# A change to a kernel

A Trainium2 kernel in Tile for eight cores. Each change is traced through the code before it is run; then its result is given, and at the end why.

## The inputs

From the reference program:

~~~python
D_MODEL = 1024
BATCH = 1
SEQ = 256
DEPTH = 1
D_MIX = D_MODEL
N_MIXERS = 4
GROUP_W = D_MIX // N_MIXERS
CONF_KERNEL = 31
CONF_GROUPS = 4
GN_EPS = 1e-5
SCONV_KERNEL = 3
ATT_HEADS = 4
HEAD_DIM = GROUP_W // ATT_HEADS
MOBA_BLOCK = 256
MOBA_TOP_K = 3
Q_BLOCK = 128
LRU_BLOCKS = 4
LRU_BLOCK_W = GROUP_W // LRU_BLOCKS
LRU_CONV = 4
LRU_C = 8.0
D_FF = 4 * D_MODEL
RMS_EPS = 1e-6
CONF_COLS = 2 * GROUP_W
SC_COLS = 3 * GROUP_W
ATT_COLS = 3 * GROUP_W
LRU_COLS = 2 * GROUP_W
IN_COLS = CONF_COLS + SC_COLS + ATT_COLS + LRU_COLS
kernel_name = "hybrid_parallel_groups_moba_rglru_conv"
_drawn_inputs = setup_float32
def setup_float32(seed: int = 0) -> dict:
    key = jax.random.key(0)
    ks = jax.random.split(key, 24)
    f32 = jnp.float32
    def nrm(k, shape, scale):
        return jax.random.normal(k, shape, f32) * scale
    def gain(k, shape):
        return 1.0 + 0.05 * jax.random.normal(k, shape, f32)
    u = jax.random.uniform(ks[20], (DEPTH, GROUP_W), f32, 0.9, 0.999)
    base = u ** (1.0 / LRU_C)
    lru_lam = jnp.log(base) - jnp.log1p(-base)
    return {
        "x": jax.random.normal(ks[0], (BATCH, SEQ, D_MODEL), f32),
        "pre_mix_g": gain(ks[1], (DEPTH, D_MODEL)),
        "w_in": nrm(ks[2], (DEPTH, D_MODEL, IN_COLS), D_MODEL ** -0.5),
        "conf_dw_w": nrm(ks[3], (DEPTH, CONF_KERNEL, GROUP_W), CONF_KERNEL ** -0.5),
        "conf_dw_b": nrm(ks[4], (DEPTH, GROUP_W), 0.02),
        "conf_gn_g": gain(ks[5], (DEPTH, GROUP_W)),
        "conf_gn_b": nrm(ks[6], (DEPTH, GROUP_W), 0.02),
        "sconv_w": nrm(ks[7], (DEPTH, SCONV_KERNEL, GROUP_W), SCONV_KERNEL ** -0.5),
        "lru_conv_w": nrm(ks[8], (DEPTH, LRU_CONV, GROUP_W), LRU_CONV ** -0.5),
        "lru_conv_b": nrm(ks[9], (DEPTH, GROUP_W), 0.02),
        "lru_wa": nrm(ks[10], (DEPTH, LRU_BLOCKS, LRU_BLOCK_W, LRU_BLOCK_W), LRU_BLOCK_W ** -0.5),
        "lru_ba": nrm(ks[11], (DEPTH, GROUP_W), 0.02),
        "lru_wx": nrm(ks[12], (DEPTH, LRU_BLOCKS, LRU_BLOCK_W, LRU_BLOCK_W), LRU_BLOCK_W ** -0.5),
        "lru_bx": nrm(ks[13], (DEPTH, GROUP_W), 0.02),
        "lru_lam": lru_lam,
        "w_out": nrm(ks[14], (DEPTH, D_MIX, D_MODEL), D_MIX ** -0.5),
        "post_mix_g": gain(ks[15], (DEPTH, D_MODEL)),
        "pre_mlp_g": gain(ks[16], (DEPTH, D_MODEL)),
        "mlp_w1": nrm(ks[17], (DEPTH, D_MODEL, D_FF), D_MODEL ** -0.5),
        "mlp_w2": nrm(ks[18], (DEPTH, D_FF, D_MODEL), D_FF ** -0.5),
        "post_mlp_g": gain(ks[19], (DEPTH, D_MODEL)),
    }
def setup_float32(seed=0):
    import zlib
    import numpy as np
    out = dict(_drawn_inputs(seed))
    spreads = {}
    factors = {'conf_dw_b': 3.614, 'conf_gn_b': 7.267, 'lru_ba': 59.076, 'lru_bx': 35.296}
    for name, (base, spread) in spreads.items():
        noise = np.random.default_rng([zlib.crc32(name.encode()), seed]).standard_normal(out[name].shape)
        drawn = base * np.exp(spread * noise) if base else spread * noise
        out[name] = __import__('jax').numpy.asarray(drawn.astype(out[name].dtype))
    for name, factor in factors.items():
        out[name] = (out[name] * factor).astype(out[name].dtype)
    return out
def setup_inputs():
    return {k: jnp.asarray(v).astype(jnp.bfloat16) for k, v in setup_float32(0).items()}
~~~

## The kernel

This version passes the check below.

~~~python
import concourse.bass as bass
from concourse import mybir
from concourse.libnrt import ArmIdentity, PhysicalAddress
from concourse.replica_groups import get_dma_mask_from_physical, logical_to_physical_core_id
E = mybir.EngineType
AF = mybir.ActivationFunctionType
OP = mybir.AluOpType
AX = mybir.AxisListType
BF = mybir.dt.bfloat16
F32 = mybir.dt.float32
GROUPS = [list(range(8))]
_RANK = [ArmIdentity(k, n=128).logical % 8 for k in range(128)]
ALIKE = [x for x in range(1, 128) if all(_RANK[k] == _RANK[k ^ x] for k in range(128))]
ARM_ENGINES = [E.PE, E.DVE, E.Activation, E.Pool, E.SP]
NEG = -1.0e30
LN1P = [.9999964239, -.4998741238, .3317990258, -.2407338084, .1676540711, -.0953293897, .0360884937, -.0064535442]
def input_shard_spec():
    a8 = ("core_a", "core_b", "hbm")
    g4 = ("core_a", "core_b")
    vec = (None, g4)
    return {
        "conf_dw_w": (None, None, g4), "conf_dw_b": vec, "conf_gn_g": vec, "conf_gn_b": vec,
        "sconv_w": (None, None, g4), "lru_conv_w": (None, None, g4), "lru_conv_b": vec,
        "lru_wa": (None, g4, None, None), "lru_ba": vec, "lru_wx": (None, g4, None, None),
        "lru_bx": vec, "lru_lam": vec,
        "mlp_w1": (None, None, a8), "mlp_w2": (None, a8, None),
    }
def kernel(tc, ins, outs):
    nc = tc.nc
    V, S, P, T, SY = nc.vector, nc.scalar, nc.gpsimd, nc.tensor, nc.sync
    x = ins["x"][0]
    w_in = ins["w_in"][0]
    with tc.sbuf_pool(name="sb", bufs=1) as sb, tc.psum_pool(name="ps", bufs=1) as pp:
        def st(name, shape, dt=BF):
            return sb.tile(shape, dt, name=name)
        bank = [pp.tile([128, 512], F32, name=f"bank{i}") for i in range(8)]
        def pbf(i):
            return bank[i][:].bitcast(BF)
        xt = st("xt", [128, 2, 1024])
        wt = st("wt", [128, 8, 320])
        wo = st("wo", [128, 8, 1024])
        w1 = st("w1", [128, 8, 512])
        w2 = st("w2", [128, 4, 1024])
        hT = st("hT", [128, 8, 256])
        sqj = st("sqj", [128, 1024])
        sqk = st("sqk", [128, 1024])
        ident = st("ident", [128, 128])
        ones = st("ones", [128, 256])
        tri = st("tri", [128, 128])
        rows = st("rows", [8, 128])
        gcol = st("gcol", [128, 8], F32)
        ss = st("ss", [128, 2], F32)
        mhalf = st("mhalf", [128, 2], F32)
        ss2 = st("ss2", [128, 2], F32)
        rst = st("rst", [128, 2], F32)
        diag = st("diag", [128, 2, 128])
        rbc = st("rbc", [128, 256], F32)
        y = st("y", [128, 256])
        yr = st("yr", [128, 8, 32])
        xres = st("xres", [128, 256])
        xg = st("xg", [128, 256])
        gpm = st("gpm", [128, 256], F32)
        gpl = st("gpl", [128, 256], F32)
        gpo = st("gpo", [128, 256], F32)
        gp2 = st("gp2", [128, 256], F32)
        gall = st("gall", [4, 3, 256])
        gsel = st("gsel", [4, 128])
        msel = st("msel", [128, 32], F32)
        bsel = st("bsel", [128, 128])
        rsel = st("rsel", [128, 2, 32])
        epsn = st("epsn", [128, 1], F32)
        crow = st("crow", [64, 64])
        crov = st("crov", [8, 64])
        crol = st("crol", [8, 64])
        vcol = st("vcol", [128, 16], F32)
        cbias = st("cbias", [128, 1])
        bcg = st("bcg", [128, 1], F32)
        bcol = st("bcol", [128, 1], F32)
        zf = st("zf", [128, 128], F32)
        cp = st("cp", [128, 128], F32)
        crs = st("crs", [8, 64])
        coef = st("coef", [64, 8], F32)
        rstb = st("rstb", [128, 2])
        grb = st("grb", [128, 2])
        lamc = st("lamc", [64, 1])
        ln_ = st("ln_", [64, 8], F32)
        ccol = st("ccol", [128, 64], F32)
        ctap = st("ctap", [128, 32])
        cmat = st("cmat", [128, 64])
        hsel = st("hsel", [128, 2])
        lconv = st("lconv", [128, 16, 64])
        sdiag = st("sdiag", [128, 3, 64])
        ua = st("ua", [128, 256])
        ub = st("ub", [128, 256])
        uc = st("uc", [128, 256])
        zb = st("zb", [128, 288])
        th = st("th", [128, 256])
        sq = st("sq", [128, 128])
        bc = st("bc", [128, 4], F32)
        gv = st("gv", [128, 2], F32)
        gr = st("gr", [128, 2], F32)
        f0 = st("f0", [128, 128], F32)
        f1 = st("f1", [128, 128], F32)
        f2 = st("f2", [128, 128], F32)
        f3 = st("f3", [128, 128], F32)
        f4 = st("f4", [128, 128], F32)
        f5 = st("f5", [128, 128], F32)
        h0 = st("h0", [128, 128], F32)
        hc = st("hc", [128, 1], F32)
        tr = st("tr", [128, 128])
        ti = st("ti", [128, 128])
        xc = st("xc", [128, 128])
        gs = st("gs", [128, 128])
        g1 = st("g1", [128, 128])
        g2 = st("g2", [128, 128])
        g3 = st("g3", [128, 128])
        gg = st("gg", [128, 128])
        wld = st("wld", [64, 2, 64])
        wab = st("wab", [128, 2, 128])
        qa = st("qa", [128, 256])
        ka = st("ka", [128, 256])
        pe_ = st("pexp", [128, 384])
        pt = st("ptT", [128, 384])
        vv = st("vv", [128, 2, 64])
        nm = st("nm", [128, 2], F32)
        sm = st("sm", [128, 2], F32)
        rsm = st("rsm", [128, 2], F32)
        est = st("est", [64, 4], F32)
        sp = st("sp", [128, 4], F32)
        rsl = st("rsl", [128, 2, 32])
        dmy = st("dmy", [128, 2], F32)
        def warm(n, w=256):
            for _ in range(n):
                T.matmul(bank[7][:, 0:w], lhsT=ones[:, 0:128], rhs=ones[:, 0:w], start=True, stop=True)
        with tc.manual_schedule(engines={E.PE, E.DVE, E.Activation, E.Pool, E.SP}):
            V.memset(dmy[:], 1.0)
            V.memset(crow[:], 0.0)
            V.memset(ones[:], 1.0)
            V.memset(crov[:], 0.0)
            V.memset(crol[:], 0.0)
            V.memset(crs[:], 0.0)
            for i in range(8):
                V.memset(coef[:, 4 * (i % 2) + i // 2:4 * (i % 2) + i // 2 + 1], 4.0 * LN1P[i])
            V.memset(epsn[:], 1e-6)
            V.memset(mhalf[:], -0.5)
            V.memset(zb[:], 0.0)
            SY.dma_start(out=xt[:, 0, :], in_=x[0:128, :])
            S.dma_start(out=xt[:, 1, :], in_=x[128:256, :])
            S.activation(dmy[:, 0:1], dmy[:, 0:1], AF.Exp)
            S.dma_start(out=rows[:], in_=ins["pre_mix_g"][0].rearrange("(k p) -> k p", p=128))
            S.dma_start(out=crow[0:31, :], in_=ins["conf_dw_w"][0])
            S.dma_start(out=crow[32:36, :], in_=ins["lru_conv_w"][0])
            pid = SY.partition_id()
            wk = w_in.rearrange("(k p) f -> p k f", p=128)
            wtv = wt[:].rearrange("p k (i f) -> p k i f", i=5)
            base = (pid // 2) * 64
            kd = pid % 2
            first = base + kd * 2048
            second = base + 768 + (1 - kd) * 512
            third = base + 512 + (1 - kd) * 1280
            for i, off in enumerate((first, first + 256, second, second + 256)):
                SY.dma_start(out=wtv[:, :, i], in_=wk[:, :, bass.ds(off, 64)])
            SY.dma_start(out=wld[:, 0, :], in_=ins["lru_wa"][0, 0])
            SY.dma_start(out=wld[:, 1, :], in_=ins["lru_wx"][0, 0])
            SY.dma_start(out=wtv[:, :, 4], in_=wk[:, :, bass.ds(third, 64)])
            P.affine_select(out=ident[:], in_=ones[:, 0:128], pattern=[[-1, 128]], compare_op=OP.is_equal,
                            fill=0.0, base=0, channel_multiplier=1)
            P.dma_start(out=lamc[:], in_=ins["lru_lam"][0].unsqueeze(1))
            P.dma_start(out=crs[0:3, :], in_=ins["sconv_w"][0])
            for i, (dst, nme) in enumerate([(crol, "lru_conv_b"), (crol, "lru_ba"), (crol, "lru_bx"),
                                            (crov, "conf_dw_b"), (crov, "conf_gn_g"), (crov, "conf_gn_b")]):
                P.dma_start(out=dst[i % 3:i % 3 + 1, :], in_=ins[nme][:, :])
            wov = ins["w_out"][0].rearrange("(i g c) d -> i c g d", i=4, g=4)
            wod = wo[:].rearrange("p (g s) d -> p s g d", s=2)
            small = []
            for i, nme in enumerate(["post_mix_g", "pre_mlp_g", "post_mlp_g"]):
                small.append((gall[:, i, :], ins[nme][0].rearrange("(j f) -> j f", j=4)))
            for g_ in range(0, 4, 2):
                for s_, m_, i_ in ((0, 0, 0), (0, 1, 2), (1, 0, 3), (1, 1, 1)):
                    SY.dma_start(out=wod[64 * m_:64 * m_ + 64, s_, g_:g_ + 2], in_=wov[i_, :, g_:g_ + 2])
                    if small:
                        dst, src = small.pop(0)
                        SY.dma_start(out=dst, in_=src)
            w1v = ins["mlp_w1"][0].rearrange("(k p) f -> p k f", p=128)
            w2v = ins["mlp_w2"][0].rearrange("(k p) f -> p k f", p=128)
            for j in range(4):
                V.tensor_copy(gsel[:, 32 * j:32 * j + 32], ident[0:4, j:j + 1].to_broadcast([4, 32]))
            warm(10)
            first_exchange = tc.collective(replica_groups=GROUPS, shared_outs=[yr[:]], sems=1)
            cc = first_exchange.__enter__()
            for aid in tc.SwitchCoreId([E.PE, E.DVE, E.Activation, E.Pool], n=128, alike=ALIKE):
                r = aid.logical % 8
                g, kind = r // 2, r % 2
                def vcols(src):
                    for hh in range(2):
                        T.transpose(pbf(6)[hh * 64:hh * 64 + 64, 512:520], src[:], ident[0:8, 0:8])
                def vcopy():
                    V.tensor_copy(vcol[:, 0:8], pbf(6)[:, 512:520])
                V.memset(rsl[:], 0.0)
                for t in range(2):
                    V.tensor_copy(rsl[:, t, 16 * t:16 * t + 16], ident[:, 16 * r:16 * r + 16])
                if kind == 0:
                    V.memset(cmat[:], -1.0 / 64)
                    V.memset(hsel[:], 0.0)
                    V.memset(cbias[:], 0.0)
                    V.memset(ctap[:], 0.0)
                    V.memset(hsel[0:64, 0:1], 1.0 / 64)
                    V.memset(hsel[64:128, 1:2], 1.0 / 64)
                    V.tensor_tensor(cmat[0:64, :], cmat[0:64, :], ident[0:64, 0:64], op=OP.add)
                    V.tensor_tensor(cmat[64:128, :], cmat[64:128, :], ident[64:128, 64:128], op=OP.add)
                else:
                    V.memset(wab[:], 0.0)
                    V.memset(zf[:], 0.0)
                for t in range(2):
                    V.scalar_tensor_tensor(sqk[:, 0:512], xt[:, t, 0:512], 1.0, xt[:, t, 0:512], op0=OP.mult, op1=OP.mult,
                                           accum_out=ss[:, t:t + 1])
                    S.activation(sqj[:, 0:512], xt[:, t, 512:1024], AF.Square, accum_out=ss2[:, t:t + 1])
                hb = [(0, k) for k in range(4)] + [(1, k) for k in range(3)] + [(4, 0)]
                for t in range(2):
                    for k in range(8):
                        if t == 1 and k == 0:
                            T.transpose(pbf(5)[:, 0:8], rows[:], ident[0:8, 0:8])
                        b, o = hb[k][0], hb[k][1] * 256
                        T.transpose(pbf(b)[:, o + t * 128:o + t * 128 + 128], xt[:, t, k * 128:(k + 1) * 128], ident[:])
                if kind == 1:
                    S.activation(ln_[:, 0:1], lamc[:], AF.Abs)
                    S.activation(ln_[:, 1:2], ln_[:, 0:1], AF.Exp, scale=-1.0)
                V.tensor_copy(gcol[:], pbf(5)[:, 0:8])
                V.tensor_tensor(ss[:], ss[:], ss2[:], op=OP.add)
                def dve_ht(k):
                    b, o = hb[k][0], hb[k][1] * 256
                    V.tensor_scalar(hT[:, k, :], pbf(b)[:, o:o + 256], gcol[:, k:k + 1], None, op0=OP.mult)
                dve_ht(0)
                V.tensor_scalar(rst[:], ss[:], 1.0 / 1024, 1e-6, op0=OP.mult, op1=OP.add)
                P.tensor_tensor(rstb[:], rst[:], mhalf[:], op=OP.pow)
                for k in (1, 2, 3, 7):
                    dve_ht(k)
                for k in (4, 5, 6):
                    S.activation(hT[:, k, :], pbf(1)[:, (k - 4) * 256:(k - 4) * 256 + 256], AF.Copy, scale=gcol[:, k:k + 1])
                if kind == 0:
                    P.memset(tri[:], 0.0)
                    P.affine_select(out=tri[:], in_=tri[:], pattern=[[-1, 128]], compare_op=OP.is_ge,
                                    fill=NEG, base=0, channel_multiplier=1)
                    P.memset(qa[64:65, :], 2.0 ** (-2.0 * (g + 1)))
                    P.iota(ka[64:65, :], pattern=[[1, 256]], base=0, channel_multiplier=0,
                           allow_small_or_imprecise_dtypes=True)
                else:
                    P.tensor_tensor(ln_[:, 2:3], ln_[:, 1:2], ln_[:, 1:2], op=OP.mult)
                    P.tensor_scalar(est[:, 0:4], coef[:, 4:8], ln_[:, 1:2], None, op0=OP.mult)
                    P.tensor_tensor(est[:, 0:4], est[:, 0:4], coef[:, 0:4], op=OP.add)
                    P.tensor_scalar(ln_[:, 3:4], lamc[:], -4.0, 0.0, op0=OP.mult, op1=OP.max)
                    for a_ in (2, 1, 0):
                        P.tensor_scalar(est[:, a_:a_ + 1], est[:, a_ + 1:a_ + 2], ln_[:, 2:3], est[:, a_:a_ + 1],
                                        op0=OP.mult, op1=OP.add)
                    for hh in range(2):
                        P.tensor_scalar(sp[hh * 64:hh * 64 + 64, 0:1], est[:, 0:1], ln_[:, 1:2], ln_[:, 3:4],
                                        op0=OP.mult, op1=OP.add)
                for hh in range(2):
                    T.transpose(pbf(6)[hh * 64:hh * 64 + 64, 0:64], crow[:], ident[0:64, 0:64])
                for j in range(4):
                    for t in range(2):
                        T.matmul(bank[7][32 * j:32 * j + 32, 256:512], lhsT=rsl[:, t, :],
                                 rhs=xt[:, t, 256 * j:256 * j + 256], start=t == 0, stop=t == 1,
                                 tile_position=(0, 32 * j))
                psA, psB = bank[2][:, 0:256], bank[3][:, 0:256]
                V.tensor_copy(ccol[:], pbf(6)[:, 0:64])
                for i, k in enumerate((0, 1, 4, 2, 3, 5, 7, 6)):
                    T.matmul(psA, lhsT=wt[:, k, 0:128], rhs=hT[:, k, :], start=i == 0, stop=i == 7)
                    if i == 4:
                        for t in range(2):
                            T.matmul(bank[5][:, t * 128:t * 128 + 128], lhsT=rstb[:, t:t + 1].to_broadcast([128, 128]),
                                     rhs=ident[:], start=True, stop=True)
                S.copy(rbc[:], bank[5][:, 0:256])
                S.copy(xres[:], bank[7][:, 256:512])
                vcols(crov if kind == 0 else crol)
                def gains(b):
                    for (bk, o), i, dst in zip(b, range(3), (gpm, gpl, gpo)):
                        T.matmul(bank[bk][:, o:o + 256], lhsT=gsel[:], rhs=gall[:, i, :], start=True, stop=True)
                    for (bk, o), i, dst in zip(b, range(3), (gpm, gpl, gpo)):
                        S.copy(dst[:], bank[bk][:, o:o + 256])
                if kind == 0:
                    V.tensor_scalar(ctap[0:64, 0:31], ccol[0:64, 0:31], 0.5, None, op0=OP.mult)
                    V.tensor_scalar(ctap[64:128, 0:30], ccol[64:128, 1:31], 0.5, None, op0=OP.mult)
                    tapv = ctap[:].rearrange("p (i two) -> p i two", two=2)
                    def taps(eng, a_, n_):
                        eng.tensor_tensor(lconv[:, a_:a_ + n_, :], cmat[:].unsqueeze(1).to_broadcast([128, n_, 64]),
                                          tapv[:, a_:a_ + n_, 0:1].to_broadcast([128, n_, 64]), op=OP.mult)
                    taps(P, 4, 6)
                    taps(P, 10, 6)
                    V.tensor_tensor(ua[:], psA, rbc[:], op=OP.mult)
                    taps(V, 0, 4)
                    S.activation(th[0:64, :], ua[64:128, :], AF.Tanh, scale=0.5)
                    for k in range(8):
                        T.matmul(psB, lhsT=wt[:, k, 128:256], rhs=hT[:, k, :], start=k == 0, stop=k == 7)
                    vcopy()
                    V.scalar_tensor_tensor(zb[0:64, 30:286], th[0:64, :], 1.0, ua[0:64, :], op0=OP.add, op1=OP.mult)
                    V.tensor_copy(zb[64:128, 29:285], zb[0:64, 30:286])
                    V.scalar_tensor_tensor(qa[0:64, :], psB[0:64, :], 0.125, rbc[0:64, :], op0=OP.mult, op1=OP.mult)
                    V.tensor_tensor(ka[0:64, :], psB[64:128, :], rbc[64:128, :], op=OP.mult)
                    V.tensor_copy(cbias[0:64, :], vcol[0:64, 0:1])
                    V.tensor_scalar(bc[:, 1:3], vcol[:, 1:3], 0.5, None, op0=OP.mult)
                    V.tensor_copy(rst[:], rstb[:])
                    psc = bank[0][:, 0:128]
                    s0, s1 = bank[1][:, 0:128], bank[2][:, 0:256]
                    for i in range(16):
                        for hh in range(2):
                            T.matmul(bank[0][hh * 64:hh * 64 + 64, 0:128], lhsT=lconv[:, i, :],
                                     rhs=zb[:, 2 * i + 128 * hh:2 * i + 128 * hh + 128], start=i == 0, stop=i == 15)
                        if i == 11:
                            for hh in range(2):
                                T.matmul(bank[5][hh * 64:hh * 64 + 64, 310:311], lhsT=cmat[:], rhs=cbias[:],
                                         start=True, stop=True)
                        if i == 10:
                            T.matmul(s0, lhsT=qa[0:65, 0:128], rhs=ka[0:65, 0:128], start=True, stop=False)
                            T.matmul(s0, lhsT=ident[:], rhs=tri[:], start=False, stop=True)
                            T.matmul(s1, lhsT=qa[0:65, 128:256], rhs=ka[0:65, :], start=True, stop=False)
                            T.matmul(bank[2][:, 128:256], lhsT=ident[:], rhs=tri[:], start=False, stop=True)
                    def values(t):
                        for k in range(8):
                            T.matmul(bank[4][:, t * 64:t * 64 + 64], lhsT=hT[:, k, t * 128:t * 128 + 128],
                                     rhs=wt[:, k, 256:320], start=k == 0, stop=k == 7)
                    values(0)
                    V.tensor_reduce(nm[:, 0:1], s0, axis=AX.X, op=OP.max, negate=True)
                    V.tensor_copy(bcol[:], bank[5][:, 310:311])
                    V.tensor_reduce(nm[:, 1:2], s1, axis=AX.X, op=OP.max, negate=True)
                    V.tensor_tensor(bcg[:], bcol[:], bc[:, 1:2], op=OP.mult)
                    S.activation(pe_[:, 0:128], s0, AF.Exp, bias=nm[:, 0:1], accum_out=sm[:, 0:1])
                    S.activation(sq[:], psc, AF.Square, bias=bcol[:])
                    S.activation(pe_[:, 128:384], s1, AF.Exp, bias=nm[:, 1:2], accum_out=sm[:, 1:2])
                    S.activation(f1[:], psc, AF.Identity, scale=bc[:, 1:2], bias=bcg[:])
                    V.reciprocal(rsm[:, 0:1], sm[:, 0:1])
                    V.tensor_scalar(diag[:, 0, :], ident[:], rsm[:, 0:1], None, op0=OP.mult)
                    T.matmul(bank[5][:, 300:302], lhsT=sq[:], rhs=hsel[:], start=True, stop=True)
                    values(1)
                    V.tensor_scalar(gv[:], bank[5][:, 300:302], 1e-5, None, op0=OP.add)
                    P.tensor_tensor(grb[:], gv[:], mhalf[:], op=OP.pow)
                    warm(1)
                    V.reciprocal(rsm[:, 1:2], sm[:, 1:2])
                    V.tensor_scalar(diag[:, 1, :], ident[:], rsm[:, 1:2], None, op0=OP.mult)
                    for t in range(3):
                        T.matmul(bank[2][:, t * 128:t * 128 + 128], lhsT=pe_[:, t * 128:t * 128 + 128],
                                 rhs=diag[:, (t + 1) // 2, :], start=True, stop=True)
                    for hh in range(2):
                        T.matmul(bank[5][hh * 64:hh * 64 + 64, 0:128], lhsT=grb[:, hh:hh + 1].to_broadcast([128, 64]),
                                 rhs=ident[:], start=True, stop=True)
                    for t in range(2):
                        V.tensor_scalar(vv[:, t, :], bank[4][:, t * 64:t * 64 + 64], rst[:, t:t + 1], None, op0=OP.mult)
                    V.tensor_tensor(f2[:], f1[:], bank[5][:, 0:128], op=OP.mult)
                    S.copy(pt[:], bank[2][:, 0:384])
                    V.tensor_scalar(f4[:], f2[:], bc[:, 2:3], None, op0=OP.add)
                    pso = bank[3][64:128, 0:256]
                    warm(2)
                    T.matmul(pso, lhsT=vv[:, 0, :], rhs=pt[:, 0:256], start=True, stop=False)
                    T.matmul(bank[3][64:128, 128:256], lhsT=vv[:, 1, :], rhs=pt[:, 256:384], start=False, stop=True)
                    S.activation(f3[:], f2[:], AF.Tanh, bias=bc[:, 2:3])
                    S.copy(y[64:128, :], pso)
                    for hh in range(2):
                        q = slice(hh * 64, hh * 64 + 64)
                        V.scalar_tensor_tensor(y[0:64, hh * 128:hh * 128 + 128], f3[q, :], 1.0, f4[q, :],
                                               op0=OP.add, op1=OP.mult)
                    V.tensor_copy(w1[0:64, 0, 0:1], ident[0:64, 0:1])
                    gains(((0, 0), (1, 0), (6, 0)))
                    S.activation(dmy[:, 1:2], dmy[:, 1:2], AF.Abs_reciprocal_sqrt)
                else:
                    for i in range(2):
                        V.tensor_scalar(lconv[0:64, i, :], ident[0:64, 0:64], ccol[0:64, 32 + 2 * i:33 + 2 * i],
                                        None, op0=OP.mult)
                        V.tensor_scalar(lconv[64:128, i, :], ident[64:128, 64:128], ccol[64:128, 33 + 2 * i:34 + 2 * i],
                                        None, op0=OP.mult)
                    vcopy()
                    V.tensor_tensor(zb[0:64, 3:259], psA[0:64, :], rbc[0:64, :], op=OP.mult)
                    T.transpose(pbf(5)[64:128, 600:608], crs[:], ident[0:8, 0:8])
                    V.tensor_copy(vcol[64:128, 8:16], pbf(5)[64:128, 600:608])
                    V.tensor_copy(zb[64:128, 2:258], zb[0:64, 3:259])
                    for i in range(2):
                        S.activation(sdiag[64:128, i, :], ident[64:128, 64:128], AF.Copy, scale=vcol[64:128, 8 + i:9 + i])
                    for k in range(4):
                        T.matmul(psB, lhsT=wt[:, k, 128:256], rhs=hT[:, k, :], start=k == 0, stop=k == 7)
                    for hh in range(2):
                        for i in range(2):
                            T.matmul(bank[6][hh * 64:hh * 64 + 64, 128:256], lhsT=lconv[:, i, :],
                                     rhs=zb[:, 2 * i + 128 * hh:2 * i + 128 * hh + 128], start=i == 0, stop=i == 1)
                    S.activation(xc[:], bank[6][:, 128:256], AF.Identity, bias=vcol[:, 0:1])
                    V.tensor_scalar(bc[:, 0:2], vcol[:, 1:3], 0.5, None, op0=OP.mult)
                    for hh in range(2):
                        q = slice(hh * 64, hh * 64 + 64)
                        V.tensor_copy(wab[q, :, q], wld[:])
                    for hh in range(2):
                        V.tensor_tensor(gs[hh * 64:hh * 64 + 64, :], psA[64:128, hh * 128:hh * 128 + 128],
                                        rbc[64:128, hh * 128:hh * 128 + 128], op=OP.mult)
                    for k in range(4, 8):
                        T.matmul(psB, lhsT=wt[:, k, 128:256], rhs=hT[:, k, :], start=k == 0, stop=k == 7)
                    T.matmul(bank[0][:, 0:128], lhsT=wab[:, 0, :], rhs=xc[:], start=True, stop=True)
                    T.matmul(bank[0][:, 128:256], lhsT=wab[:, 1, :], rhs=xc[:], start=True, stop=True)
                    S.activation(g1[:], gs[:], AF.Square)
                    S.activation(sdiag[64:128, 2, :], ident[64:128, 64:128], AF.Copy, scale=vcol[64:128, 10:11])
                    V.scalar_tensor_tensor(g2[:], g1[:], 1.0 / 0.044715, gs[:], op0=OP.add, op1=OP.mult)
                    S.activation(tr[:], bank[0][:, 0:128], AF.Tanh, scale=0.5, bias=bc[:, 0:1])
                    S.activation(ti[:], bank[0][:, 128:256], AF.Tanh, scale=0.5, bias=bc[:, 1:2])
                    S.activation(g3[:], g2[:], AF.Tanh, scale=0.7978845608028654 * 0.044715)
                    V.tensor_scalar(h0[:], tr[:], 1.0, sp[:, 0:1], op0=OP.add, op1=OP.mult)
                    S.activation(f0[:], h0[:], AF.Exp, scale=-1.0)
                    S.activation(f1[:], h0[:], AF.Tanh)
                    pss, ps3 = bank[1][64:128, 0:256], bank[4][64:128, 0:256]
                    for k in range(8):
                        T.matmul(ps3, lhsT=wt[:, k, 256:320], rhs=hT[:, k, :], start=k == 0, stop=k == 7)
                    P.tensor_tensor(f5[:], ti[:], xc[:], op=OP.mult)
                    P.tensor_tensor(f5[:], f5[:], xc[:], op=OP.add)
                    P.tensor_tensor(f2[:], f0[:], f0[:], op=OP.mult)
                    V.tensor_tensor(ub[64:128, :], psB[0:64, :], rbc[0:64, :], op=OP.mult)
                    V.tensor_tensor(uc[64:128, :], psB[64:128, :], rbc[64:128, :], op=OP.mult)
                    V.scalar_tensor_tensor(gg[:], g3[:], 1.0, gs[:], op0=OP.add, op1=OP.mult)
                    V.tensor_tensor(th[64:128, :], ub[64:128, :], uc[64:128, :], op=OP.mult)
                    V.tensor_tensor_scan(cp[64:128, :], f0[64:128, :], zf[64:128, :], 1.0, op0=OP.mult, op1=OP.add)
                    V.scalar_tensor_tensor(f3[:], f2[:], 1.0, f1[:], op0=OP.add, op1=OP.mult)
                    S.activation(f4[:], f3[:], AF.Sqrt, scale=0.0625)
                    P.tensor_tensor(cp[64:128, :], cp[64:128, :], gg[64:128, :], op=OP.mult)
                    warm(7)
                    T.matmul(pss, lhsT=sdiag[64:128, 2, :], rhs=th[64:128, :], start=True, stop=False)
                    T.matmul(bank[1][64:128, 1:256], lhsT=sdiag[64:128, 1, :], rhs=th[64:128, 0:255], start=False, stop=False)
                    T.matmul(bank[1][64:128, 2:256], lhsT=sdiag[64:128, 0, :], rhs=th[64:128, 0:254], start=False, stop=True)
                    V.tensor_tensor(ub[64:128, :], ps3, rbc[64:128, :], op=OP.mult)
                    S.copy(uc[64:128, :], pss)
                    P.tensor_tensor(y[64:128, :], uc[64:128, :], ub[64:128, :], op=OP.mult)
                    gains(((2, 0), (3, 0), (6, 0)))
                    S.activation(dmy[:, 1:2], dmy[:, 1:2], AF.Abs_reciprocal_sqrt)
                    warm(11)
                    V.tensor_tensor(f2[:], f4[:], f5[:], op=OP.mult)
                    V.tensor_tensor_scan(h0[:], f0[:], f2[:], 0.0, op0=OP.mult, op1=OP.add)
                    V.tensor_copy(hc[64:128, :], h0[0:64, 127:128])
                    V.tensor_tensor(f3[64:128, :], h0[64:128, :], gg[64:128, :], op=OP.mult)
                    V.tensor_tensor(y[0:64, 0:128], h0[0:64, :], gg[0:64, :], op=OP.mult)
                    V.scalar_tensor_tensor(y[0:64, 128:256], cp[64:128, :], hc[64:128, :], f3[64:128, :],
                                           op0=OP.mult, op1=OP.add)
                    V.tensor_copy(w1[0:64, 0, 0:1], ident[0:64, 0:1])
            for k in (0, 2, 4, 6, 1, 3, 5, 7):
                SY.dma_start(out=w1[:, k, :], in_=w1v[:, k, :])
            (s1_,) = cc.sems
            inc = cc.remote_dma_broadcast_einops(
                yr[:].rearrange("p r (t q) -> p r t q", t=2), y[:].rearrange("p (t s q) -> p t s q", t=2, s=8),
                remote_sem=s1_, rearrange="R p t S q -> S p R t q")
            cc.wait_inc(s1_, inc, acquire=[yr[:]])
            first_exchange.__exit__(None, None, None)
            V.tensor_tensor(gp2[:], gpm[:], gpl[:], op=OP.mult)
            V.tensor_reduce(msel[:], ident[:].rearrange("p (a q) -> p q a", q=32), axis=AX.X, op=OP.add)
            V.tensor_scalar(bsel[:].rearrange("p (a q) -> p a q", q=32), msel[:].unsqueeze(1).to_broadcast([128, 4, 32]),
                            1.0 / 1024, None, op0=OP.mult)
            V.tensor_tensor(xg[:], xres[:], gpl[:], op=OP.mult)
            psy = bank[0][:, 0:256]
            warm(8)
            for k in range(8):
                for j in range(4):
                    T.matmul(bank[0][32 * j:32 * j + 32, 0:256], lhsT=yr[:, k, :], rhs=wo[:, k, 256 * j:256 * j + 256],
                             start=k == 0, stop=k == 7, tile_position=(0, 32 * j))
            n1 = st("n1", [128, 4])
            n2 = st("n2", [128, 8], F32)
            junk = st("junk", [128, 256])
            junk2 = st("junk2", [128, 256])
            x2 = st("x2", [128, 256], F32)
            yg = st("yg", [128, 256], F32)
            yg2 = st("yg2", [128, 256], F32)
            h2 = st("h2", [128, 256])
            h2T = st("h2T", [128, 2, 128])
            ag = [st(f"ag{i}", [128, 8, n]) for i, n in enumerate((64, 64, 128))]
            rl = st("rl", [128, 4, 256])
            aT = st("aT", [128, 4, 256])
            part = st("part", [128, 2, 1024])
            red = [st(f"red{t}", [128, n]) for t, n in enumerate((1024, 512, 384, 128))]
            zg = st("zg", [128, 2, 256], F32)
            ov = st("ov", [128, 2, 256])
            oall = [st(f"oall{t}", [128, 1024]) for t in range(2)]
            with nc.allow_low_precision(reason="quarter sums in bf16"):
                S.activation(junk[:], psy, AF.Square, accum_out=n1[:, 0:1])
            V.tensor_tensor(yg2[:], psy, gp2[:], op=OP.mult)
            warm(2)
            T.matmul(bank[1][:, 0:1], lhsT=bsel[:], rhs=n1[:, 0:1], start=True, stop=True)
            warm(6)
            S.activation(n2[:, 0:1], bank[1][:, 0:1], AF.Abs_reciprocal_sqrt, bias=epsn[:])
            for c in range(2):
                q = slice(c * 128, c * 128 + 128)
                V.scalar_tensor_tensor(h2[:, q], yg2[:, q], n2[:, 0:1], xg[:, q], op0=OP.mult, op1=OP.add)
                T.transpose(pbf(3 - c)[:, 0:128], h2[:, q], ident[:])
            S.copy(h2T[:, 0, :], pbf(3)[:, 0:128])
            V.tensor_copy(h2T[:, 1, :], pbf(2)[:, 0:128])
            pieces = [(0, 0, 64), (0, 64, 64), (1, 0, 128)]
            with tc.collective(replica_groups=GROUPS, shared_outs=[a_[:] for a_ in ag], sems=3) as cc:
                incs = [cc.remote_dma_broadcast_einops(ag[i][:], h2T[:, c, o:o + n], remote_sem=cc.sems[i],
                                                       repeat="R p f -> S p R f") for i, (c, o, n) in enumerate(pieces)]
                for i in range(3):
                    cc.wait_inc(cc.sems[i], incs[i], acquire=[ag[i][:]])
            S.copy(w2[:, 0, 0:1], h2T[:, 1, 127:128])
            for k in range(4):
                SY.dma_start(out=w2[:, k, :], in_=w2v[:, k, :])
            V.memset(rsel[:], 0.0)
            with nc.allow_low_precision(reason="sums of a single one"):
                for t in range(2):
                    V.tensor_reduce(rsel[:, t, 16 * t:16 * t + 16], ident[:].rearrange("p (a q) -> p q a", q=16),
                                    axis=AX.X, op=OP.add)
            V.tensor_tensor(yg[:], psy, gpm[:], op=OP.mult)
            V.scalar_tensor_tensor(x2[:], yg[:], n2[:, 0:1], xres[:], op0=OP.mult, op1=OP.add)
            with nc.allow_low_precision(reason="quarter sums in bf16"):
                S.activation(junk2[:], x2[:], AF.Square, accum_out=n1[:, 1:2])
            warm(8)
            for i, (c, o, n) in enumerate(pieces):
                agv = ag[i][:].rearrange("p s (j t q) -> p j t s q", t=2, q=16)
                for m in range(4):
                    pm = bank[4 + m][:, 0:256] if m < 3 else bank[3][:, 0:256]
                    for jj in range(n // 32):
                        j = o // 32 + jj
                        T.matmul(pm, lhsT=w1[:, 2 * j + c, m * 128:m * 128 + 128], rhs=agv[:, jj],
                                 start=c == 0 and j == 0, stop=c == 1 and j == 3)
                    if c == 1:
                        S.activation(rl[:, m, :], pm, AF.Relu)
                        V.tensor_tensor(aT[:, m, :], rl[:, m, :], rl[:, m, :], op=OP.mult)
            T.matmul(bank[7][:, 300:301], lhsT=bsel[:], rhs=n1[:, 1:2], start=True, stop=True)
            V.tensor_scalar(n2[:, 1:2], bank[7][:, 300:301], 1e-6, None, op0=OP.add)
            V.scalar_tensor_tensor(n2[:, 2:3], n2[:, 1:2], 1e-6, n2[:, 1:2], op0=OP.mult, op1=OP.mult)
            def chain(t, pairs, b, bs):
                for (i, j, o, d, n) in pairs:
                    T.matmul(bank[b][32 * j:32 * j + 32, d:d + n], lhsT=rsel[:, t, :], rhs=red[i][:, o:o + n],
                             start=True, stop=True, tile_position=(0, 32 * j))
                psz = bank[b][:, 0:256]
                with nc.allow_low_precision(reason="quarter sums in bf16"):
                    S.activation(junk[:], psz, AF.Square, accum_out=n1[:, 2 + t:3 + t])
                V.tensor_tensor(zg[:, t, :], psz, gpo[:], op=OP.mult)
                T.matmul(bank[bs][:, 0:1], lhsT=bsel[:], rhs=n1[:, 2 + t:3 + t], start=True, stop=True)
                S.activation(n2[:, 4 + t:5 + t], bank[bs][:, 0:1], AF.Abs_reciprocal_sqrt, bias=n2[:, 2:3])
                V.scalar_tensor_tensor(ov[:, t, :], zg[:, t, :], n2[:, 4 + t:5 + t], x2[:], op0=OP.mult, op1=OP.add)
            outv = outs[0][0].rearrange("(t p) f -> t p f", t=2)
            def finish(cc, t):
                for arm in tc.SwitchCoreId([E.Pool, E.SP], n=128):
                    me = arm.logical % 8
                    home = arm.logical - me
                    node = arm.node_id_4
                    phys0 = logical_to_physical_core_id(home, node)
                    to = PhysicalAddress.from_phys(phys0, node_id=node)
                    for j in range(4):
                        cc.remote_dma(oall[t][16 * me:16 * me + 16, 256 * j:256 * j + 256],
                                      ov[32 * j + 16 * t:32 * j + 16 * t + 16, t, :],
                                      remote_sem=cc.sems[4 + t], pid=to.pnc, routing_id=to.rid,
                                      dma_engine_mask=get_dma_mask_from_physical(arm.pa.phys, phys0))
                    if me == 0:
                        total = 0
                        for o in range(8):
                            m_ = get_dma_mask_from_physical(logical_to_physical_core_id(home + o, node), phys0)
                            total += 4 * bin(m_).count("1")
                        cc.wait_inc(cc.sems[4 + t], total, acquire=[oall[t][:]])
                        SY.dma_start(out=outv[t], in_=oall[t][:])
            with tc.collective(replica_groups=GROUPS, shared_outs=[a_[:] for a_ in red] + [a_[:] for a_ in oall],
                               sems=6) as cc:
                incs = []
                def send(i, t, o, n):
                    incs.append(cc.remote_dma_broadcast_einops(red[i][:], part[:, t, o:o + n], remote_sem=cc.sems[i],
                                                               rearrange="R (S p) c -> S (R p) c"))
                for m in range(4):
                    for n_ in range(2):
                        T.matmul(bank[n_][:], lhsT=aT[:, m, 0:128], rhs=w2[:, m, n_ * 512:n_ * 512 + 512],
                                 start=m == 0, stop=m == 3)
                V.tensor_copy(part[:, 0, 0:512], bank[0][:])
                S.copy(part[:, 0, 512:1024], bank[1][:])
                send(0, 0, 0, 1024)
                for i, (o, n, b) in enumerate(((0, 512, 4), (512, 384, 5), (896, 128, 7))):
                    for m in range(4):
                        T.matmul(bank[b][:, 0:n], lhsT=aT[:, m, 128:256], rhs=w2[:, m, o:o + n],
                                 start=m == 0, stop=m == 3)
                    if i != 1:
                        V.tensor_copy(part[:, 1, o:o + n], bank[b][:, 0:n])
                    else:
                        S.copy(part[:, 1, o:o + n], bank[b][:, 0:n])
                    send(1 + i, 1, o, n)
                cc.wait_inc(cc.sems[0], incs[0], acquire=[red[0][:]])
                chain(0, [(0, j, 256 * j, 0, 256) for j in range(4)], 6, 2)
                finish(cc, 0)
                for i in (1, 2, 3):
                    cc.wait_inc(cc.sems[i], incs[i], acquire=[red[i][:]])
                chain(1, [(1, 0, 0, 0, 256), (1, 1, 256, 0, 256), (2, 2, 0, 0, 256), (2, 3, 256, 0, 128), (3, 3, 0, 128, 128)], 0, 3)
                finish(cc, 1)
~~~

## The check

Each version is built for the chip and then run in the instruction-level simulator with its race detector on. The run must end, and the outputs must be finite and agree with the reference within bounds. A version can fail by a data race, a semaphore race, a deadlock, NaN or inf, wrong values, a read of memory that it has not written, or a refusal by the build. The simulator fills memory that was never written with NaN and refuses most reads of bytes that still belong to an earlier tile. Tile gives a tile its slot at its first write; tiles of one tag take their slots in the order in which the code first writes them, while other ready work may be reordered; a deadlock over slots is found when the kernel is built. The race detector takes semaphore waits and drains, with what follows from them, as order. Queue order serves between TensorE's matmuls and transposes, except in the row-tile case below; on another engine it does not order a compute instruction's write after an earlier compute instruction's read, whatever the distance. It also counts as data races, when nothing orders them, two engines on one PSUM bank and 32-partition quadrant, reads included; two matmuls from different row tiles of one tiling mode into one bank and quadrant; and two Pool instructions in which different Q7 cores both read or both write the same 16 partitions, the cores being counted from each operand's start partition. A wait on an engine's compute instruction covers its earlier compute instructions. Most reads of SBUF or PSUM bytes last written under another tensor's name are refused, padding included.

## Change 1, to the kernel above

~~~diff
--- before.py
+++ after.py
@@ -67,7 +67,7 @@
         gsel = st("gsel", [4, 128])
         msel = st("msel", [128, 32], F32)
         bsel = st("bsel", [128, 128])
-        rsel = st("rsel", [128, 2, 32])
+        rsel = st("rsel", [128, 5, 32])
         epsn = st("epsn", [128, 1], F32)
         crow = st("crow", [64, 64])
         crov = st("crov", [8, 64])
@@ -198,7 +198,8 @@
                     V.tensor_copy(vcol[:, 0:8], pbf(6)[:, 512:520])
                 V.memset(rsl[:], 0.0)
                 for t in range(2):
-                    V.tensor_copy(rsl[:, t, 16 * t:16 * t + 16], ident[:, 16 * r:16 * r + 16])
+                    V.tensor_copy(rsl[:, t, 16 * t:16 * t + 16].rearrange("p (b q) -> p b q", q=8),
+                                  ident[:].rearrange("p (b s q) -> p b s q", s=8, q=8)[:, :, r])
                 if kind == 0:
                     V.memset(cmat[:], -1.0 / 64)
                     V.memset(hsel[:], 0.0)
@@ -437,7 +438,7 @@
                 SY.dma_start(out=w1[:, k, :], in_=w1v[:, k, :])
             (s1_,) = cc.sems
             inc = cc.remote_dma_broadcast_einops(
-                yr[:].rearrange("p r (t q) -> p r t q", t=2), y[:].rearrange("p (t s q) -> p t s q", t=2, s=8),
+                yr[:].rearrange("p r (t q) -> p r t q", t=4), y[:].rearrange("p (t s q) -> p t s q", t=4, s=8),
                 remote_sem=s1_, rearrange="R p t S q -> S p R t q")
             cc.wait_inc(s1_, inc, acquire=[yr[:]])
             first_exchange.__exit__(None, None, None)
@@ -452,7 +453,7 @@
                 for j in range(4):
                     T.matmul(bank[0][32 * j:32 * j + 32, 0:256], lhsT=yr[:, k, :], rhs=wo[:, k, 256 * j:256 * j + 256],
                              start=k == 0, stop=k == 7, tile_position=(0, 32 * j))
-            n1 = st("n1", [128, 4])
+            n1 = st("n1", [128, 8])
             n2 = st("n2", [128, 8], F32)
             junk = st("junk", [128, 256])
             junk2 = st("junk2", [128, 256])
@@ -466,9 +467,9 @@
             aT = st("aT", [128, 4, 256])
             part = st("part", [128, 2, 1024])
             red = [st(f"red{t}", [128, n]) for t, n in enumerate((1024, 512, 384, 128))]
-            zg = st("zg", [128, 2, 256], F32)
-            ov = st("ov", [128, 2, 256])
-            oall = [st(f"oall{t}", [128, 1024]) for t in range(2)]
+            zg = st("zg", [128, 3, 256], F32)
+            ov = st("ov", [128, 3, 256])
+            oall = [st(f"oall{t}", [n, 1024]) for t, n in enumerate((128, 64, 64))]
             with nc.allow_low_precision(reason="quarter sums in bf16"):
                 S.activation(junk[:], psy, AF.Square, accum_out=n1[:, 0:1])
             V.tensor_tensor(yg2[:], psy, gp2[:], op=OP.mult)
@@ -493,16 +494,17 @@
                 SY.dma_start(out=w2[:, k, :], in_=w2v[:, k, :])
             V.memset(rsel[:], 0.0)
             with nc.allow_low_precision(reason="sums of a single one"):
-                for t in range(2):
-                    V.tensor_reduce(rsel[:, t, 16 * t:16 * t + 16], ident[:].rearrange("p (a q) -> p q a", q=16),
-                                    axis=AX.X, op=OP.add)
+                V.tensor_reduce(rsel[:, 0, 0:16], ident[:].rearrange("p (a q) -> p q a", q=16), axis=AX.X, op=OP.add)
+            for b in range(2):
+                for hh in range(2):
+                    V.tensor_copy(rsel[:, 1 + 2 * b + hh, 16 + 8 * b:24 + 8 * b], rsel[:, 0, 8 * hh:8 * hh + 8])
             V.tensor_tensor(yg[:], psy, gpm[:], op=OP.mult)
             V.scalar_tensor_tensor(x2[:], yg[:], n2[:, 0:1], xres[:], op0=OP.mult, op1=OP.add)
             with nc.allow_low_precision(reason="quarter sums in bf16"):
                 S.activation(junk2[:], x2[:], AF.Square, accum_out=n1[:, 1:2])
             warm(8)
             for i, (c, o, n) in enumerate(pieces):
-                agv = ag[i][:].rearrange("p s (j t q) -> p j t s q", t=2, q=16)
+                agv = ag[i][:].rearrange("p s (j u q) -> p j u s q", u=4, q=8)
                 for m in range(4):
                     pm = bank[4 + m][:, 0:256] if m < 3 else bank[3][:, 0:256]
                     for jj in range(n // 32):
@@ -517,7 +519,8 @@
             V.scalar_tensor_tensor(n2[:, 2:3], n2[:, 1:2], 1e-6, n2[:, 1:2], op0=OP.mult, op1=OP.mult)
             def chain(t, pairs, b, bs):
                 for (i, j, o, d, n) in pairs:
-                    T.matmul(bank[b][32 * j:32 * j + 32, d:d + n], lhsT=rsel[:, t, :], rhs=red[i][:, o:o + n],
+                    sel = 0 if t == 0 else 2 * t - 1 + j // 2
+                    T.matmul(bank[b][32 * j:32 * j + 32, d:d + n], lhsT=rsel[:, sel, :], rhs=red[i][:, o:o + n],
                              start=True, stop=True, tile_position=(0, 32 * j))
                 psz = bank[b][:, 0:256]
                 with nc.allow_low_precision(reason="quarter sums in bf16"):
@@ -526,7 +529,8 @@
                 T.matmul(bank[bs][:, 0:1], lhsT=bsel[:], rhs=n1[:, 2 + t:3 + t], start=True, stop=True)
                 S.activation(n2[:, 4 + t:5 + t], bank[bs][:, 0:1], AF.Abs_reciprocal_sqrt, bias=n2[:, 2:3])
                 V.scalar_tensor_tensor(ov[:, t, :], zg[:, t, :], n2[:, 4 + t:5 + t], x2[:], op0=OP.mult, op1=OP.add)
-            outv = outs[0][0].rearrange("(t p) f -> t p f", t=2)
+            quarters = ((0, 1), (2,), (3,))
+            first_token = (0, 128, 192)
             def finish(cc, t):
                 for arm in tc.SwitchCoreId([E.Pool, E.SP], n=128):
                     me = arm.logical % 8
@@ -534,24 +538,26 @@
                     node = arm.node_id_4
                     phys0 = logical_to_physical_core_id(home, node)
                     to = PhysicalAddress.from_phys(phys0, node_id=node)
-                    for j in range(4):
-                        cc.remote_dma(oall[t][16 * me:16 * me + 16, 256 * j:256 * j + 256],
-                                      ov[32 * j + 16 * t:32 * j + 16 * t + 16, t, :],
-                                      remote_sem=cc.sems[4 + t], pid=to.pnc, routing_id=to.rid,
-                                      dma_engine_mask=get_dma_mask_from_physical(arm.pa.phys, phys0))
+                    for i, u in enumerate(quarters[t]):
+                        for j in range(4):
+                            a_ = 32 * j + 8 * u
+                            cc.remote_dma(oall[t][64 * i + 8 * me:64 * i + 8 * me + 8, 256 * j:256 * j + 256],
+                                          ov[a_:a_ + 8, t, :],
+                                          remote_sem=cc.sems[4 + t], pid=to.pnc, routing_id=to.rid,
+                                          dma_engine_mask=get_dma_mask_from_physical(arm.pa.phys, phys0))
                     if me == 0:
                         total = 0
                         for o in range(8):
                             m_ = get_dma_mask_from_physical(logical_to_physical_core_id(home + o, node), phys0)
-                            total += 4 * bin(m_).count("1")
+                            total += 4 * len(quarters[t]) * bin(m_).count("1")
                         cc.wait_inc(cc.sems[4 + t], total, acquire=[oall[t][:]])
-                        SY.dma_start(out=outv[t], in_=oall[t][:])
+                        SY.dma_start(out=outs[0][0][first_token[t]:first_token[t] + oall[t].shape[0], :], in_=oall[t][:])
             with tc.collective(replica_groups=GROUPS, shared_outs=[a_[:] for a_ in red] + [a_[:] for a_ in oall],
-                               sems=6) as cc:
+                               sems=7) as cc:
                 incs = []
                 def send(i, t, o, n):
                     incs.append(cc.remote_dma_broadcast_einops(red[i][:], part[:, t, o:o + n], remote_sem=cc.sems[i],
-                                                               rearrange="R (S p) c -> S (R p) c"))
+                                                               rearrange="R (h S p) c -> S (R h p) c", sizes={"h": 2, "p": 8}))
                 for m in range(4):
                     for n_ in range(2):
                         T.matmul(bank[n_][:], lhsT=aT[:, m, 0:128], rhs=w2[:, m, n_ * 512:n_ * 512 + 512],
@@ -559,19 +565,28 @@
                 V.tensor_copy(part[:, 0, 0:512], bank[0][:])
                 S.copy(part[:, 0, 512:1024], bank[1][:])
                 send(0, 0, 0, 1024)
-                for i, (o, n, b) in enumerate(((0, 512, 4), (512, 384, 5), (896, 128, 7))):
+                for i, (b, c, o, n, bk) in enumerate(((0, 0, 0, 512, 4), (1, 0, 512, 384, 5), (1, 384, 896, 128, 7))):
                     for m in range(4):
-                        T.matmul(bank[b][:, 0:n], lhsT=aT[:, m, 128:256], rhs=w2[:, m, o:o + n],
-                                 start=m == 0, stop=m == 3)
+                        rows8 = aT[:, m, 128 + 64 * b:192 + 64 * b]
+                        for hh in range(2):
+                            T.matmul(bank[bk][64 * hh:64 * hh + 64, 0:n], lhsT=rows8,
+                                     rhs=w2[:, m, 512 * hh + c:512 * hh + c + n], start=m == 0, stop=m == 3,
+                                     tile_position=(0, 64 * hh))
                     if i != 1:
-                        V.tensor_copy(part[:, 1, o:o + n], bank[b][:, 0:n])
+                        V.tensor_copy(part[:, 1, o:o + n], bank[bk][:, 0:n])
                     else:
-                        S.copy(part[:, 1, o:o + n], bank[b][:, 0:n])
-                    send(1 + i, 1, o, n)
+                        S.copy(part[:, 1, o:o + n], bank[bk][:, 0:n])
+                    incs.append(cc.remote_dma_broadcast_einops(
+                        red[1 + i][:], part[:, 1, o:o + n], remote_sem=cc.sems[1 + i],
+                        rearrange="R (h S p) c -> S (R h p) c", sizes={"h": 2, "p": 8}))
                 cc.wait_inc(cc.sems[0], incs[0], acquire=[red[0][:]])
                 chain(0, [(0, j, 256 * j, 0, 256) for j in range(4)], 6, 2)
                 finish(cc, 0)
-                for i in (1, 2, 3):
+                cc.wait_inc(cc.sems[1], incs[1], acquire=[red[1][:]])
+                chain(1, [(1, j, 256 * (j % 2), 0, 256) for j in range(4)], 1, 4)
+                finish(cc, 1)
+                for i in (2, 3):
                     cc.wait_inc(cc.sems[i], incs[i], acquire=[red[i][:]])
-                chain(1, [(1, 0, 0, 0, 256), (1, 1, 256, 0, 256), (2, 2, 0, 0, 256), (2, 3, 256, 0, 128), (3, 3, 0, 128, 128)], 0, 3)
-                finish(cc, 1)
+                chain(2, [p_ for j in (0, 2) for p_ in ((2, j, 0, 0, 256), (2, j + 1, 256, 0, 128), (3, j + 1, 0, 128, 128))],
+                      0, 3)
+                finish(cc, 2)
~~~

### Trace

1. Hunks in order.
- `rsel` grows to five selectors.
- `rsl` selects 8 tokens from each 64-token quarter.
- The first exchange splits `y` and `yr` with `t=4`.
- `n1` becomes 8 wide; `zg` and `ov` get three slices; `oall` becomes three tiles of 128, 64 and 64 rows.
- `rsel` is built by one reduce and four copies.
- `agv` uses `u=4, q=8`.
- `chain` picks `sel`.
- `finish` loops over `quarters`, changes its total, and writes token ranges.
- The collective has 7 semaphores.
- Sends use `R (h S p) c -> S (R h p) c` with `sizes`.
- The second half computes 64-row matmuls on two column tiles of banks 4, 5 and 7.
- There are three chains, on banks 6/2, 1/4 and 0/3.

2. Does `rsl` pick the right tokens? `ident[:]` splits 128 columns as b=2, s=8, q=8, and `[:, :, r]` leaves [128,2,8]. The output slice of 16 columns splits as b=2, q=8, so the shapes agree. For r=0, t=0 the columns are 0..7 and 64..71. For r=3, t=1, b=1 the token is 128+64+24+q at column 24+q. For r=7 they are 56..63 and 120..127. With u=2t+b, column 8u+q holds token 64u+8r+q. The preceding `V.memset(rsl[:], 0.0)` fills the rest.

3. Does the first exchange agree with that order? `y[:]` as (t s q) with t=4, s=8 gives q=8, so token is 64t+8S+q. `yr` as r, t=4, q=8 puts it at column 8t+q. The partition dim `p` stays alone, and every byte of `yr` is covered: 8 ranks of 32 columns. Runs shrink from 32 to 16 bytes, which costs DMA efficiency. `inc` comes from the call itself, so the wait follows the call's own count. The `w_out` output at row 32j+8u+q therefore pairs with `xres` at the same row.

4. Gathered activations: `h2T` columns are 32j+8u+q. For i=0, n=64: `p s (j u q)` gives j=2, and `agv[:, jj]` is [128,4,8,8], 256 columns ordered u, s, q, hence global token 64u+8s+q. For i=2, n=128, j runs 0..3, and jj=3 reads columns 96..127. The three free dims match the dim count of the old `t s q` operand. `w1` index `2*j+c` is unchanged and correct, because features 256j+128c belong to chunk 2j+c.

5. The new selectors. The reduce writes `rsel[:, 0, 0:16]` with ones where p mod 16 equals the column, inside the low-precision context. Copies: b=0, hh=0 writes slot 1 columns 16..23 from 0..7; b=0, hh=1 writes slot 2 columns 16..23 from 8..15; b=1, hh=1 writes slot 4 columns 24..31. All else is zero from `V.memset(rsel[:], 0.0)`. These are Vector read-after-write pairs on one engine. The Vector page warns that queue order alone does not protect that, and no `tile_critical` or raw semaphore appears; Tile's dependency tracking adds the waits from tile accesses, as with the memset before the reduce.

6. The first-half send: part row is token 64h+8S+p. Destination S receives it at row 16R+8h+p. `rsel[:,0]` then sums R and puts h, p at output row 8h+p, which is u=0 or 1. `sizes` fixes h=2, p=8, leaving S=8, so 16 rows per rank fill 128.

7. Can the source pattern be addressed? For one S the source partitions are 8S..8S+7 and 64+8S..64+8S+7, two blocks 64 apart. The Trainium skill's DMA page states that an SBUF-side pattern whose non-leading dim steps whole partitions mis-addresses on the chip. If `remote_dma_broadcast_einops` emitted h and p as two pattern dims, the second block would be wrong or refused. If it emits one DMA per block, or walks partitions otherwise, the result is right. The lowering of that call and its acceptance of `sizes` are not printed. The destination rows 16R..16R+15 are contiguous. This place stays open as the largest risk.

8. The second-half matmuls. For b=0, lhsT is `aT[:, m, 128:192]`, 64 columns; output partitions 0..63 and 64..127 at positions (0,0) and (0,64). For hh=1, i=0, rhs is `w2[:, m, 512:1024]`, 512 columns, one full bank. For i=2, hh=1 rhs is 896..1023. Do the `start` flags clash between hh=0 and hh=1? By the PSUM page, clearing goes by bank and written quadrants, and these quadrants are disjoint. Both use row tile 0 over all 128 rows, so the different-row-tile conflict does not arise.

9. Columns to chains. Part row 64hh+8S+p, column c, is output column 512hh+c for quarter 2. `red[1]` row is 16R+8hh+p. Chain 1: j=0 uses sel 1, columns 0..255; j=1 sel 1, 256..511; j=2 sel 2, 0..255; j=3 sel 2, 256..511. So output group j gets 256j, at rows 16..23, which is u=2. Chain 2: j=0 gets `red[2]` 0..255; j=1 gets `red[2]` 256..383 and `red[3]` 0..127; j=2 and j=3 repeat with sel 4. Widths 256+128+128 equal 512, at rows 24..31. The two `start=True` writes for j=1 touch disjoint columns and neither accumulates afterwards.

10. Unselected rows: each 32-row block is fully written, with zeros outside the selected quarter, so squares are finite and `n2[:, 2:3]` supplies a positive bias. `n1` reaches column 4 of 8, `n2` column 6 of 8. No column is read by `bsel` before its own Square.

11. PSUM reuse. Bank 1 was read by `S.copy(part[:, 0, 512:1024], bank[1][:])`, bank 4 by the Vector copy, bank 0 by another Vector copy, bank 3 by Relu. Chains rewrite them later. Tile serializes same-bank pairs of two engines, and within a chain this also covers the Scalar Square beside the Vector multiply on `psz`.

12. Output. t=0, me=3, u=1: `oall[0]` rows 88..95 from `ov[32j+8:32j+16, 0]`, token 64+24+q; correct. t=2, me=7: rows 56..63 of `oall[2]`, source 32j+24..32j+31, token 192+56+q. The stores cover 0:128, 128:192, 192:256. `outs[0][0]` is [256,1024]. Sources are finite, written by the full-tile `ov[:, t, :]` op.

13. Semaphores 4, 5, 6 serve the three finishes; 0..3 serve the sends, so 7 suffice. The total is 4 or 8 DMAs per core times the mask's set bits. Does an 8-row DMA still post one increment per mask bit? The Trainium skill says HWDGE fills in for unused engines; for these remote DMAs it does not say. Only core 0 waits there, and every core's sends of all parts are issued before, so no cycle of waits forms.

14. Space growth is near 4 KiB per partition, against buffers far below 208 KiB; no close sum is involved. Names `quarters`, `first_token` and `rows8` are defined before use, and `chain` has its own `b`.

15. Weighing: token order, column mapping, selectors and counts agree throughout. The riskiest new access is the two-block source partition pattern of `R (h S p) c`; the line that makes it consistent is `rsel[:, sel, :]` over rows (R h p), while its lowering is unprinted. A refusal by the builder would come first if that pattern is not supported; wrong values would follow otherwise. The forecast is a pass.

Verdict before the run: it passes the check (chance of passing: 70 in 100).

### Result

The version passed the check.

## Why change 1 passed

A near version read memory that it had not written, or went out of bounds:

~~~text
concourse.bass_interp.WorkerFailure: Worker process crashed during simulation: 1 (exit code 1)
Worker 1 raised ValueError: oall1_1809: access pattern [[8192, 8], [1, 8192]] at element offset 0, with 2-byte elements, spans bytes [0, 16384) of each partition, counted from the tensor's first byte there, but the tensor's bytes there are [0, 2048). On trn2 a run past the end does not wrap into the next partition: it lands on whatever is allocated after the tensor in the same one. Keep the access inside the tensor, or allocate one tensor that covers the whole range
~~~

From that version to this one:

~~~diff
--- before.py
+++ after.py
@@ -199,5 +199,6 @@
                 V.memset(rsl[:], 0.0)
                 for t in range(2):
-                    V.tensor_copy(rsl[:, t, 16 * t:16 * t + 16], ident[:, 16 * r:16 * r + 16])
+                    V.tensor_copy(rsl[:, t, 16 * t:16 * t + 16].rearrange("p (b q) -> p b q", q=8),
+                                  ident[:].rearrange("p (b s q) -> p b s q", s=8, q=8)[:, :, r])
                 if kind == 0:
                     V.memset(cmat[:], -1.0 / 64)
@@ -438,5 +439,5 @@
             (s1_,) = cc.sems
             inc = cc.remote_dma_broadcast_einops(
-                yr[:].rearrange("p r (t q) -> p r t q", t=2), y[:].rearrange("p (t s q) -> p t s q", t=2, s=8),
+                yr[:].rearrange("p r (t q) -> p r t q", t=4), y[:].rearrange("p (t s q) -> p t s q", t=4, s=8),
                 remote_sem=s1_, rearrange="R p t S q -> S p R t q")
             cc.wait_inc(s1_, inc, acquire=[yr[:]])
@@ -529,7 +530,6 @@
                 S.activation(n2[:, 4 + t:5 + t], bank[bs][:, 0:1], AF.Abs_reciprocal_sqrt, bias=n2[:, 2:3])
                 V.scalar_tensor_tensor(ov[:, t, :], zg[:, t, :], n2[:, 4 + t:5 + t], x2[:], op0=OP.mult, op1=OP.add)
-            halves = outs[0][0].rearrange("(t p) f -> t p f", t=2)
-            late = halves[1].rearrange("(r b q) f -> b r q f", b=2, q=8)
-            first_row, n_rows = (0, 16, 24), (16, 8, 8)
+            quarters = ((0, 1), (2,), (3,))
+            first_token = (0, 128, 192)
             def finish(cc, t):
                 for arm in tc.SwitchCoreId([E.Pool, E.SP], n=128):
@@ -539,19 +539,18 @@
                     phys0 = logical_to_physical_core_id(home, node)
                     to = PhysicalAddress.from_phys(phys0, node_id=node)
-                    for j in range(4):
-                        a_, n = 32 * j + first_row[t], n_rows[t]
-                        cc.remote_dma(oall[t][n * me:n * me + n, 256 * j:256 * j + 256], ov[a_:a_ + n, t, :],
-                                      remote_sem=cc.sems[4 + t], pid=to.pnc, routing_id=to.rid,
-                                      dma_engine_mask=get_dma_mask_from_physical(arm.pa.phys, phys0))
+                    for i, u in enumerate(quarters[t]):
+                        for j in range(4):
+                            a_ = 32 * j + 8 * u
+                            cc.remote_dma(oall[t][64 * i + 8 * me:64 * i + 8 * me + 8, 256 * j:256 * j + 256],
+                                          ov[a_:a_ + 8, t, :],
+                                          remote_sem=cc.sems[4 + t], pid=to.pnc, routing_id=to.rid,
+                                          dma_engine_mask=get_dma_mask_from_physical(arm.pa.phys, phys0))
                     if me == 0:
                         total = 0
                         for o in range(8):
                             m_ = get_dma_mask_from_physical(logical_to_physical_core_id(home + o, node), phys0)
-                            total += 4 * bin(m_).count("1")
+                            total += 4 * len(quarters[t]) * bin(m_).count("1")
                         cc.wait_inc(cc.sems[4 + t], total, acquire=[oall[t][:]])
-                        if t == 0:
-                            SY.dma_start(out=halves[0], in_=oall[t][:])
-                        else:
-                            SY.dma_start(out=late[t - 1], in_=oall[t][:].rearrange("(r q) f -> r q f", q=8))
+                        SY.dma_start(out=outs[0][0][first_token[t]:first_token[t] + oall[t].shape[0], :], in_=oall[t][:])
             with tc.collective(replica_groups=GROUPS, shared_outs=[a_[:] for a_ in red] + [a_[:] for a_ in oall],
                                sems=7) as cc:
~~~

The easiest place to break is the store of 64 gathered rows for a late quarter. The rule, from the message and the Trainium skill's DMA page: an SBUF-side pattern takes partitions from dim 0 only, and a later dim runs along one partition.

The near version kept 16 consecutive tokens per rank, so a late tile held tokens 128+16·me+8b+q. It wrote them with `late[t - 1]` and `oall[t][:].rearrange("(r q) f -> r q f", q=8)`. There q steps whole partitions. With 1024 columns, q and f merge into the message's `[1, 8192]` under `[8192, 8]`: 8192 elements of 2 bytes are 16384 bytes, against the tensor's 2048. The message names oall1.

The passing version changes the token order instead. `rsl` and the `t=4` exchange put token 64u+8·me+q at column 8u+q. Row 8·me+q of a late `oall` is then token `first_token[t]`+8·me+q, contiguous, so `in_=oall[t][:]` keeps dim 0 as the only partition dim. The `quarters` loop gives `oall[0]` rows 64i+8·me+q, also in token order. The `(h S p)` sends passed in the simulator; a chip was not run.

The trace in hindsight. Step 12 decided it: its rows (88..95 for me=3, u=1; 56..63 for me=7) recount correctly, and the three stores cover 256 tokens in order. It did not say that a plain `oall[t][:]` is what keeps dim 0 alone in the store. Space growth recounts to 3784 bytes, near the 4 KiB stated. Step 7 rested on the unprinted lowering of the broadcast and step 13 on the unprinted increments per mask bit; the pass settles both for the simulator only. Step 7 cited the very rule that stopped the near version, but applied it to the send, not to the store.

To carry over. When a change regroups tokens across partitions, check every plain `dma_start` whose SBUF side is split by `rearrange` on its partition dim: there only dim 0 may step partitions, so choose a row order that makes the store a plain whole-tile copy, or do the blocking with separate DMAs or on the DRAM side.
